# A change to a kernel

A Trainium2 kernel in raw Bass. Each change is traced through the code before it is run; then its result is given, and at the end why.

## The inputs

From the reference program:

~~~python
D_MODEL = 1024
BATCH = 1
SEQ = 1024
DEPTH = 2
HEAD_DIM = 64
N_HEADS = D_MODEL // HEAD_DIM
N_HEADS_A = N_HEADS // 2
N_HEADS_B = N_HEADS - N_HEADS_A
N_HEADS_C = N_HEADS
IDX_HEADS = 16
IDX_DIM = 64
TOPK_MAX = 256
DIL_PATTERNS = ((128, 1), (512, 4), (2048, 16))
Q_BLOCK = 128
D_FF = 2816
CONV_WIDTH = 3
P_DIM = 256
ROPE_THETA = 10000.0
EPS = 1e-6
N_EVEN = (DEPTH + 1) // 2
N_ODD = DEPTH // 2
EVEN_SPLITS = (N_HEADS_A * HEAD_DIM,) * 3 + (N_HEADS_A,) + (N_HEADS_B * HEAD_DIM,) * 3 + (IDX_HEADS * IDX_DIM, IDX_DIM, IDX_HEADS)
WIN_EVEN = int(sum(EVEN_SPLITS))
WIN_ODD = 3 * N_HEADS_C * HEAD_DIM
kernel_name = "fox_dsa_dilated_hybrid_trunk"
_drawn_inputs = setup_inputs
def setup_inputs(seed: int = 0) -> dict:
    key = jax.random.key(seed)
    ks = jax.random.split(key, 24)
    f32 = jnp.float32
    nrm = lambda k, shape, sc: jax.random.normal(k, shape, f32) * sc
    gain = lambda k, shape: 1.0 + 0.05 * jax.random.normal(k, shape, f32)
    return {
        "x": nrm(ks[0], (BATCH, SEQ, D_MODEL), 1.0),
        "p": nrm(ks[1], (DEPTH, BATCH, SEQ, P_DIM), 1.0),
        "norm_mix": gain(ks[2], (DEPTH, D_MODEL)),
        "w_in_even": nrm(ks[3], (N_EVEN, D_MODEL, WIN_EVEN), D_MODEL ** -0.5),
        "b_forget": 3.0 + 0.5 * jax.random.normal(ks[4], (N_EVEN, N_HEADS_A), f32),
        "q_norm_a": gain(ks[5], (N_EVEN, HEAD_DIM)),
        "k_norm_a": gain(ks[6], (N_EVEN, HEAD_DIM)),
        "q_norm_b": gain(ks[7], (N_EVEN, HEAD_DIM)),
        "k_norm_b": gain(ks[8], (N_EVEN, HEAD_DIM)),
        "w_in_odd": nrm(ks[9], (N_ODD, D_MODEL, WIN_ODD), D_MODEL ** -0.5),
        "q_norm_c": gain(ks[10], (N_ODD, HEAD_DIM)),
        "k_norm_c": gain(ks[11], (N_ODD, HEAD_DIM)),
        "w_out": nrm(ks[12], (DEPTH, D_MODEL, D_MODEL), 0.5 * D_MODEL ** -0.5),
        "norm_ffn": gain(ks[13], (DEPTH, D_MODEL)),
        "w_gate": nrm(ks[14], (DEPTH, D_MODEL, D_FF), D_MODEL ** -0.5),
        "w_up": nrm(ks[15], (DEPTH, D_MODEL, D_FF), D_MODEL ** -0.5),
        "conv_w": nrm(ks[16], (DEPTH, CONV_WIDTH, D_FF), CONV_WIDTH ** -0.5),
        "conv_b": nrm(ks[17], (DEPTH, D_FF), 0.02),
        "w_down": nrm(ks[18], (DEPTH, D_FF, D_MODEL), 0.5 * D_FF ** -0.5),
        "norm_ple": gain(ks[19], (DEPTH, D_MODEL)),
        "w_ple_gate": nrm(ks[20], (DEPTH, D_MODEL, D_MODEL), D_MODEL ** -0.5),
        "w_ple_proj": nrm(ks[21], (DEPTH, P_DIM, D_MODEL), 0.5 * P_DIM ** -0.5),
    }
def setup_inputs(seed=0):
    import zlib
    import numpy as np
    out = dict(_drawn_inputs(seed))
    spreads = {}
    factors = {'norm_mix': 4.154,
     'q_norm_a': 8.0,
     'k_norm_a': 8.0,
     'q_norm_b': 8.0,
     'k_norm_b': 8.0,
     'q_norm_c': 8.0,
     'k_norm_c': 8.0,
     'conv_b': 6.852,
     'norm_ple': 8.0}
    for name, (base, spread) in spreads.items():
        noise = np.random.default_rng([zlib.crc32(name.encode()), seed]).standard_normal(out[name].shape)
        drawn = base * np.exp(spread * noise) if base else spread * noise
        out[name] = __import__('jax').numpy.asarray(drawn.astype(out[name].dtype))
    for name, factor in factors.items():
        out[name] = (out[name] * factor).astype(out[name].dtype)
    return out
~~~

## The kernel

This version passes the check below. Parts that the changes do not touch are left out, as marked.

~~~python
from collections import namedtuple
from contextlib import ExitStack
import numpy as np
import concourse.bass as bass
from concourse import mybir
ALU = mybir.AluOpType
ACT = mybir.ActivationFunctionType
AX_X = mybir.AxisListType.X
F32 = mybir.dt.float32
F32R = mybir.dt.float32r
BF16 = mybir.dt.bfloat16
I32 = mybir.dt.int32
# ... lines 13 to 31 left out
TAILW = 88
KB = 1024
MERGED_AT, HI_AT, LO_AT, STRIP_AT = (32 * n * KB for n in range(4))
EXTRA_AT, SMALL_AT = 160 * KB, 172 * KB
INDEX_SRC = [3080, 3592]
HEADS_SRC = [0, 512, 1544, 2056, 1024, 2568]
ODD_VALUES = (4, 5)
def host_tables():
# ... lines 40 to 46 left out
    mult = np.zeros(dist.shape)
# ... lines 48 to 51 left out
    square = np.stack([np.eye(P), np.triu(np.ones((P, P))), np.ones((P, P)), fold]).astype(np.float32)
    bits = np.broadcast_to((1 << np.arange(30, -1, -1)).astype(np.int32), (P, 31))
    seen = (np.arange(P)[:, None] + P * np.arange(TSEL, NT)[None, :] + 1).astype(np.float32)
    return {"c_rope": rope, "c_mask": np.stack([causal, dil]), "c_square": square,
# ... lines 56 to 76 left out
    def sem(self, name):
        self.used.append(self.nc.alloc_semaphore(f"{self.name}_{name}"))
        return self.used[-1]
# ... lines 80 to 86 left out
    def __init__(self, st, xn, junk, gain, at=None):
# ... lines 88 to 90 left out
class Feed:
    def __init__(self, st, src, hi, lo, banks, ident, gain=None, norm=None, slot=lambda t: t, first=0, first_root=None, tag="f_"):
        self.src, self.hi, self.lo, self.banks, self.ident, self.gain, self.slot = src, hi, lo, banks, ident, gain, slot
        self.norm, self.first, self.first_root = norm, first, first if first_root is None else first_root
# ... lines 95 to 99 left out
    def square(self, act, t):
# ... lines 101 to 114 left out
    def scale(self, dve, t):
        n = t - self.first
# ... lines 117 to 124 left out
    def turn(self, pe, t):
        n = t - self.first
# ... lines 127 to 139 left out
    def round(self, act, t):
        for h in range(2):
            act.wait_ge(self.turned, 2 * (t - self.first) + h + 1)
            act.activation(self.hi[self.part(t, h)], self.banks[t % 2][h].rearrange("p (k n) -> p k n", n=P),
                           ACT.Copy).then_inc(self.rounded, 1)
    def rest(self, dve, t):
        for h in range(2):
            dve.wait_ge(self.rounded, 2 * (t - self.first) + h + 1)
            dve.tensor_tensor(self.lo[self.part(t, h)], self.banks[t % 2][h].rearrange("p (k n) -> p k n", n=P),
                              self.hi[self.part(t, h)].bitcast(F32), ALU.subtract).then_inc(self.rested, 1)
    def ready(self, pe, t):
        pe.wait_ge(self.rested, 2 * (t - self.first + 1))
def index_projection_stage(nc, name, x, x_src, square, square_src, gain, hi, lo, strips, tails, proj, at, tail, rope):
    S = len(strips)
# ... lines 154 to 158 left out
    ident = square[:, 0, :]
    with Stage(nc, name) as st:
# ... lines 161 to 183 left out
        def _(sp):
# ... lines 185 to 193 left out
            sp.dma_start(square[:], square_src).then_inc(square_in, 16)
# ... lines 195 to 220 left out
        def _(act):
# ... lines 222 to 224 left out
            def square(t):
                act.wait_ge(x_in[t], 16)
                feed.square(act, t)
            square(0)
            square(1)
# ... lines 230 to 232 left out
            square(2)
# ... lines 234 to 236 left out
            square(3)
            for u in range(NT * S):
                s, t = u // NT, u % NT
                if u == NT + 2:
                    for h in range(2):
                        act.wait_ge(tok_done, h + 1)
                        act.activation(tail[:, 4 * h:4 * h + 4, :], tp[:, 2 + h, 0:4 * TAILW].rearrange("p (t c) -> p t c", c=TAILW),
# ... lines 244 to 246 left out
                if s == 0 and t + 4 < NT:
                    square(t + 4)
# ... lines 249 to 278 left out
        def _(dve):
# ... lines 280 to 314 left out
            key = tail[:, :, KI_AT:KI_AT + HD].rearrange("p t (i d) -> p t i d", i=2)
# ... lines 316 to 380 left out
def projection_stage(nc, name, x, buf, ident, proj, vsplit, stats, next_head=None):
    S = len(buf.strips)
# ... lines 383 to 387 left out
    with Stage(nc, name) as st:
# ... lines 389 to 394 left out
        feed = Feed(st, x, hi, lo, [[tp[:, 2 * i + h, :] for h in range(2)] for i in range(2)], ident, buf.gain, buf.norm,
                    slot=buf.slot, first=AHEAD, first_root=ROOTS)
        n_tab_in, n_raw_in, n_step = (st.sem(n) for n in ("n_tab_in", "n_raw_in", "n_step"))
# ... lines 398 to 405 left out
        def _(sp):
            for b in range(2):
                sp.sem_inc(raw_in[b], 16 * CH // 2)
            for u in range(NT * S):
# ... lines 410 to 415 left out
                if next_head is not None and (s, t) == (S - 1, 1):
# ... lines 417 to 419 left out
                    next_head.load(sp, 0, 0, n_raw_in)
                    next_head.load_tables(sp, n_tab_in)
# ... lines 422 to 432 left out
        def _(act):
# ... lines 434 to 439 left out
            act.sem_inc(hi_ready, CH)
            for u in range(NT * S):
# ... lines 442 to 458 left out
                if s == 0 and t + 4 < NT:
                    feed.square(act, t + 4)
# ... lines 461 to 463 left out
        def _(pool):
# ... lines 465 to 476 left out
            pool.sem_inc(lo_ready, CH)
# ... lines 478 to 485 left out
            if next_head is not None:
                pool.wait_ge(filled, NT * (S - 1))
                pool.wait_ge(rstd_step, 2 * QK + 1)
                next_head.first_scaled(pool, n_raw_in, n_step)
                next_head.first_rotated(pool, n_tab_in, n_step)
# ... lines 491 to 588 left out
def output_stage(nc, name, merged, buf, hi, lo, ident, x, nxt, x_src=None):
    S = 2
# ... lines 591 to 594 left out
    with Stage(nc, name) as st:
# ... lines 596 to 602 left out
        n_raw_in = [st.sem(f"n_raw_in{b}") for b in range(2)]
# ... lines 604 to 607 left out
        def _(sp):
# ... lines 609 to 617 left out
            for b in range(2):
                for dst, src in zip(nxt.raw, nxt.sources):
                    sp.dma_start(dst[:, b, :].rearrange("p (k n) -> p k n", n=P),
                                 src[:, b * P:(b + 1) * P].rearrange("(k p) n -> p k n", p=P)).then_inc(n_raw_in[b], 16)
        @block.scalar
        def _(act):
# ... lines 624 to 627 left out
            def split_next(b):
                act.wait_ge(n_raw_in[b], 32)
# ... lines 630 to 640 left out
            for t in range(AHEAD):
                act.wait_ge(added, NT + t + 1)
                nfeed.square(act, t)
# ... lines 644 to 697 left out
def ple_stage(nc, name, x, buf, ident, nxt=None, final=None):
# ... lines 699 to 705 left out
    with Stage(nc, name) as st:
# ... lines 707 to 709 left out
        feed = Feed(st, x, hi, lo, [[tp[:, 2 * i + h, :] for h in range(2)] for i in range(2)], ident, buf.gain, buf.norm,
                    slot=buf.slot, first=AHEAD, first_root=ROOTS)
        if nxt is not None:
            nfeed = Feed(st, x, nxt.hi, nxt.lo, feed.banks, ident, nxt.gain, nxt.norm, slot=nxt.slot, tag="n_")
            n_raw_in = [st.sem(f"n_raw_in{b}") for b in range(2)]
# ... lines 715 to 723 left out
        def _(sp):
# ... lines 725 to 730 left out
            if nxt is not None:
                sp.wait_ge(lo_ready, CH)
                nxt.load(sp, 0, n_raw_in[0])
                nxt.load(sp, 1, n_raw_in[1])
                sp.wait_ge(feed.scaled, NT - AHEAD)
                nfeed.load(sp)
                for n in range(2, nxt.CH):
                    sp.wait_ge(n_lo_ready, n - 1)
                    nxt.load(sp, n, n_raw_in[n % 2])
# ... lines 740 to 745 left out
        def _(act):
# ... lines 747 to 756 left out
            for t in range(ROOTS, NT):
                feed.square(act, t)
            split(0)
            split(1)
            for i, (s, t) in enumerate(UNITS):
# ... lines 762 to 767 left out
                if nxt is not None and i >= 12:
                    n = i - 12
                    act.wait_ge(n_raw_in[n % 2], 16 * (n // 2 + 1))
                    act.activation(nxt.chunk(0, n)[0], nxt.raw[:, n % 2, :, :], ACT.Copy).then_inc(n_hi_ready, 1)
                if nxt is not None and 8 <= i < 8 + nxt.ROOTS:
                    act.wait_ge(added, i - 3)
                    nfeed.square(act, i - 8)
# ... lines 775 to 909 left out
class Staging:
    def __init__(self, st, proj, q_at, k_at, q_gain, k_gain, rstd, q_grp, k_grp, rope, decay, gains_at):
        self.fox = decay is not None
        self.proj, self.columns, self.rstd, self.groups = proj, (q_at, k_at), rstd, (q_grp, k_grp)
        self.gain_sources, self.rope, self.decay = (q_gain, k_gain), rope, decay
        place = lambda n, shape, at: st.sb(n, [P] + shape, at=at)
        self.stage = [place("stage0", [2, NT, 2, HD], STRIP_AT), place("stage1", [2, NT, 2, HD], STRIP_AT + 32 * KB)]
        self.raw = [place("raw0", [2, NT, HD], STRIP_AT + (8 if self.fox else 16) * KB), place("raw1", [2, NT, HD], STRIP_AT + 40 * KB)]
        self.xn = place("xn", [2, NT, HD], STRIP_AT + (12 if self.fox else 20) * KB)
        self.gains = place("gains", [2, HD], gains_at)
        if self.fox:
# ... lines 921 to 929 left out
    def load_tables(self, sp, arrived):
        for i, g in enumerate(self.gain_sources):
            sp.dma_start(self.gains[:, i, :], g.partition_broadcast(P)).then_inc(arrived, 16)
        if not self.fox:
# ... lines 934 to 940 left out
    def first_gained(self, pool, i, tab_in, step):
# ... lines 942 to 945 left out
        if i == 1:
            pool.tensor_copy(self.col[:, 0, :], self.decay[:, :, 0:1].rearrange("p t o -> p (t o)")).then_inc(step, 1)
# ... lines 948 to 964 left out
def attention_stage(nc, name, head, vsplit, v_at, nh, masks, merged, m_at, ident, fold, causal, mask_load=None, staged=False,
                    next_head=None, next_out=None):
    FOX, decay, rstd = head.fox, head.decay, head.rstd
# ... lines 968 to 982 left out
    with Stage(nc, name) as st:
# ... lines 984 to 1005 left out
        n_tab_in, n_raw_in, n_step = (st.sem(n) for n in ("n_tab_in", "n_raw_in", "n_step"))
# ... lines 1007 to 1036 left out
        def _(sp):
# ... lines 1038 to 1042 left out
            if not staged:
# ... lines 1044 to 1050 left out
            if next_head is not None:
                next_head.load(sp, 0, 0, n_raw_in)
                next_head.load_tables(sp, n_tab_in)
# ... lines 1054 to 1063 left out
            if next_out is not None:
                if not staged:
# ... lines 1066 to 1078 left out
        def _(pool):
# ... lines 1080 to 1082 left out
            if staged:
                pool.sem_inc(raw_in[0], 32)
            else:
                head.first_scaled(pool, raw_in[0], first_scaled)
                pool.wait_ge(first_scaled, 2)
                if FOX:
                    pool.tensor_copy(col[:, 0, :], decay[:, :, 0:1].rearrange("p t o -> p (t o)")).then_inc(first_ready, 1)
                pool.wait_ge(first_ready, 3 if FOX else 2)
            pool.sem_inc(raw_free, 1)
            pool.sem_inc(pool_step, 2)
            def body(h, b, j):
# ... lines 1094 to 1099 left out
                pool.sem_inc(raw_free, 1)
                if j is not None:
                    pool.wait_ge(turned, j * (2 * N) + (N0 + b * N))
                if FOX:
# ... lines 1104 to 1106 left out
                    pool.tensor_copy(col[:, b, :], decay[:, :, bass.ds(h, 1)].rearrange("p t o -> p (t o)")).then_inc(pool_step, 1)
# ... lines 1108 to 1117 left out
                pool.sem_inc(stage_ready, 1)
            if not staged:
# ... lines 1120 to 1124 left out
            if next_head is not None:
                next_head.first_scaled(pool, n_raw_in, n_step)
                pool.wait_ge(turned, (nh - 2) * N + N0)
                next_head.first_rotated(pool, n_tab_in, n_step)
# ... lines 1129 to 1137 left out
        def _(act):
# ... lines 1139 to 1157 left out
            def body(h, b, first, last):
                for n, item in enumerate(ITEMS):
                    if not present(item, last):
                        act.wait_ge(rounded, nth_rounded(h, item) - 1)
                        act.sem_inc(rounded, 1)
# ... lines 1163 to 1168 left out
                    for back, g in order.copies.get(item, ()):
                        if not (back and first):
# ... lines 1171 to 1188 left out
        def _(dve):
# ... lines 1190 to 1208 left out
            def row_max(h, b, g, i):
                t = ROWS[g][i]
                dve.wait_ge(s_done, row_tile(h, g, i) + 1)
                dve.sem_inc(seen, 1)
# ... lines 1213 to 1215 left out
            def body(h, b, first, last):
                for n, item in enumerate(ITEMS):
                    if item[0] == "f":
                        if item[1] == 1 and first:
                            dve.wait_ge(drained, nth_drained(h, item) - 1)
                            dve.sem_inc(drained, 1)
# ... lines 1222 to 1229 left out
                    elif not present(item, last):
                        dve.wait_ge(drained, nth_drained(h, item) - 1)
                        dve.sem_inc(drained, 1)
# ... lines 1233 to 1238 left out
                    for ahead, g, i in order.maxima.get(item, ()):
                        if not (ahead and last):
                            if FOX and i == 0 and (ahead or not first):
# ... lines 1242 to 1246 left out
            if not staged:
# ... lines 1248 to 1280 left out
        def _(pe):
# ... lines 1282 to 1319 left out
            def body(h, b, first, last):
                for n, item in enumerate(ITEMS):
                    missing = item == ("f", 1) and first
                    if missing or not present(item, last):
                        pe.wait_ge(turned, nth(h, item) - 1)
                        pe.sem_inc(turned, 1)
                    else:
# ... lines 1327 to 1330 left out
                        elif not first:
# ... lines 1332 to 1344 left out
                    for ahead, g, i in order.logits.get(item, ()):
                        if not (ahead and last):
                            if i == 0 and (ahead or not first):
                                pe.wait_ge(drained, (h + ahead - 1) * M + (M0 + TURNED_BEFORE[g] + 1))
                            if ahead or not first or EXPS_BEFORE[g][i] > 0:
                                pe.wait_ge(exp_done, (h + ahead) * 8 + EXPS_BEFORE[g][i])
                            logits(h + ahead, 1 - b if ahead else b, g, i)
                    for back, g, k in order.values.get(item, ()):
                        if not (back and first):
                            of, buf = (h - 1, 1 - b) if back else (h, b)
                            if k == 0:
                                if g == 0:
                                    pe.wait_ge(v_in[b], (h - b) * 8 + 16)
                                if not (first and g == 0):
# ... lines 1359 to 1371 left out
            if not staged:
# ... lines 1373 to 1388 left out
SELW = sel_at(NT)
NSEL = NT - TSEL
class FirstStrip:
    def __init__(self, st, w, mask, consts, b_forget):
# ... lines 1393 to 1396 left out
        self.mask = mask
# ... lines 1398 to 1403 left out
    def load_consts(self, sp):
        for dst, src in ((self.mask[:], self.consts["mask"]), (self.bits[:], self.consts["bits"]), (self.seen[:], self.consts["seen"]),
# ... lines 1406 to 1413 left out
def indexer_stage(nc, name, proj, tail, score, ident, first):
    T0 = TSEL
    QW = NSEL * P
    with Stage(nc, name) as st:
# ... lines 1418 to 1441 left out
        def _(sp):
# ... lines 1443 to 1449 left out
            first.load_consts(sp)
            for c in range(4):
                first.load(sp, c)
# ... lines 1453 to 1458 left out
        def _(pool):
            pool.memset(score, 0.0).then_inc(zeroed, 1)
        halves = [(0, 4), (4, NSEL)]
        @block.scalar
        def _(act):
# ... lines 1464 to 1480 left out
            heads(act, body, lambda c: first.split(act, c))
        @block.vector
        def _(dve):
# ... lines 1484 to 1488 left out
            def body(h, b, more):
                for t in range(T0, NT):
                    u = h * NSEL + (t - T0)
                    cols = score[:, sel_at(t):sel_at(t + 1)]
                    dve.wait_ge(relu_done, u + 1)
                    dve.sem_inc(s_free, 1)
# ... lines 1495 to 1498 left out
            dve.sem_inc(acc_done, 2)
# ... lines 1500 to 1503 left out
            dve.tensor_scalar(wi[:], tail[:, :, WI_AT:WI_AT + IDXH], SC, None, ALU.mult).then_inc(zeroed, 1)
            dve.wait_ge(zeroed, 2)
            for n in range(2):
                lo_part(0, 0, n)
            heads(dve, body)
        @block.tensor
        def _(pe):
            def turn(h, b, n):
                lo_t, hi_t = halves[n]
                if n == 0:
                    pe.wait_ge(raw_in[b], (h - b) * 8 + 16)
                pe.wait_ge(lo_done, h * 2 + (1 + n))
                pe.sem_inc(seen, 1)
                for k in range(lo_t, hi_t):
                    mm = pe.transpose(ps_t[0:HD, n, (k - lo_t) * P:(k - lo_t + 1) * P], raw[:, b, k, :], ident)
                mm.then_inc(turned, 1)
            def body(h, b, more):
                pe.wait_ge(lo_done, h * 2 + 4)
                for t in range(T0, NT):
                    u = h * NSEL + (t - T0)
                    pe.wait_ge(s_free, u + 1)
                    for at in range(0, (t + 1) * P, 512):
                        end = min(at + 512, (t + 1) * P)
                        q = q2[:, b, (t - T0) * P:(t - T0 + 1) * P]
                        pe.matmul(ps_s[:, t % 2, at:end], q, kl[:, at:end], start=True, stop=False)
                        mm = pe.matmul(ps_s[:, t % 2, at:end], q, kh[:, at:end], start=False, stop=True)
                    mm.then_inc(s_done, 1)
                    if t - T0 < 2 and more:
                        turn(h + 1, 1 - b, t - T0)
            pe.sem_inc(s_free, 2)
            for n in range(2):
                for k in range(4):
                    mm = pe.transpose(ps_t[0:HD, n, k * P:(k + 1) * P], tail[:, n * 4 + k, KI_AT:KI_AT + HD], ident)
                mm.then_inc(turned, 1)
            for n in range(2):
                turn(0, 0, n)
            pe.wait_ge(dup_in, 32)
            heads(pe, body)
def project_select_stage(nc, name, hi, lo, strips, proj, vsplit, room, stats, score, mask, tail, square, decay, first, next_head=None):
    S = len(strips)
    QK = S - 2
    G = 512 // HD
    NB = 4
    CH = 4
    kc = KD // CH
    NH = 8
    junk, above, eq = (room[:, n * SEQ:(n + 1) * SEQ] for n in range(3))
    hits = room[:, 0:SELW // 2].bitcast(BF16)
    with Stage(nc, name) as st:
        raw = first.raw
        w_hi = [first.w_hi, st.sb("w_hi", [P, KD, 512], F32R)]
        w_lo = [first.w_lo, st.sb("w_lo", [P, KD, 512], F32R)]
        out = st.sb("out", [P, 2, 512])
        vout = st.sb("vout", [P, 2, G, 2, HD], F32R)
        square_out = st.sb("square_out", [P, NB, G, HD])
        half = st.sb("half", [P, NT, G])
        f, a, lf, before = (st.sb(n, [P, NT, NH]) for n in ("f", "a", "lf", "before"))
        bias, bits, seen = first.bias, first.bits, first.seen
        thr, cand, ok = (st.sb(n, [P, NSEL], I32) for n in ("thr", "cand", "ok"))
        cnt, sign, level, want, tmp = (st.sb(n, [P, NSEL]) for n in ("cnt", "sign", "level", "want", "tmp"))
        zeros = st.sb("zeros", [P, 1])
        acc = st.ps("acc", [P, NB, 512])
        ps_d = st.ps("d", [P, NT, NH])
        raw_in, hi_ready, lo_ready, const_in = first.raw_in, first.hi_ready, first.lo_ready, first.const_in
        stored = [st.sem(f"stored{b}") for b in range(2)]
        vstored = [st.sem(f"vstored{b}") for b in range(2)]
        filled, copied, taken, rest_done, rstd_step, half_ready = (
            st.sem(n) for n in ("filled", "copied", "taken", "rest_done", "rstd_step", "half_ready"))
        gate_ready, log_step, sums_ready, sums_done, step = (
            st.sem(n) for n in ("gate_ready", "log_step", "sums_ready", "sums_done", "step"))
        n_tab_in, n_raw_in, n_step = (st.sem(n) for n in ("n_tab_in", "n_raw_in", "n_step"))
        block = st.block()
        tiles = [(t, slice(sel_at(t), sel_at(t + 1)), t - TSEL) for t in range(TSEL, NT)]
        causal = mask[:, P:2 * P]
        def strip_loop(engine, body):
            with engine.Fori(0, QK // 2) as i:
                for b in range(2):
                    body(2 * i + b, b)
            for s in range(QK, S):
                body(s, s % 2)
        @block.sync
        def _(sp):
            def load(s, c):
                sp.wait_ge(lo_ready, CH * (s - 1) + c + 1)
                sp.dma_start(raw[:, c, :, :], strips[s][c * kc * P:(c + 1) * kc * P, :]
                             .rearrange("(k p) n -> p k n", p=P)).then_inc(raw_in[c], 16)
            for b in range(2):
                sp.sem_inc(stored[b], 16)
            for s in range(S):
                for t in range(NT):
                    if s + 1 < S and t % 2 == 0:
                        load(s + 1, t // 2)
                    rows = slice(t * P, (t + 1) * P)
                    if next_head is not None and (s, t) == (S - 1, 1):
                        for b in range(2):
                            sp.wait_ge(stored[b], 16 * (NT // 2) * QK + 16)
                        sp.wait_ge(filled, NT * (S - 1))
                        next_head.load(sp, 0, 0, n_raw_in)
                        next_head.load_tables(sp, n_tab_in)
                    if s < QK:
                        sp.wait_ge(copied, NT * s + t + 1)
                        sp.dma_start(proj[rows, s * 512:(s + 1) * 512], out[:, t % 2, :]).then_inc(stored[t % 2], 16)
                    else:
                        sp.wait_ge(rest_done, NT * (s - QK) + t + 1)
                        sp.dma_start(vsplit[rows, (s - QK) * 1024:(s - QK + 1) * 1024],
                                     vout[:, t % 2, :, :, :].bitcast(F32).rearrange("p h i d -> p (h i d)")).then_inc(vstored[t % 2], 16)
            for b in range(2):
                sp.wait_ge(stored[b], 16 * (NT // 2) * QK + 16)
                sp.wait_ge(vstored[b], 16 * (NT // 2) * (S - QK))
        @block.scalar
        def _(act):
            def split(s, b, c):
                act.wait_ge(raw_in[c], s * 16 + 16)
                if not isinstance(s, int) or s >= 2:
                    act.wait_ge(filled, NT * (s - 1) + 1)
                act.activation(w_hi[b][:, c * kc:(c + 1) * kc, :], raw[:, c, :, :], ACT.Copy).then_inc(hi_ready, 1)
            def head_unit(s, t):
                act.wait_ge(filled, NT * s + t + 1)
                act.wait_ge(stored[t % 2], (s * (NT // 2) + (t // 2 + 1)) * 16)
                act.activation(out[:, t % 2, :], acc[:, t % NB, :], ACT.Copy).then_inc(copied, 1)
                for g in range(G):
                    sq = act.activation(square_out[:, t % NB, g, :], acc[:, t % NB, g * HD:(g + 1) * HD], ACT.Square,
                                        accum_out=stats[:, t, bass.ds(s * G + g, 1)])
                sq.then_inc(taken, 1)
            def value_unit(s, t):
                v = NT * (s - QK) + t
                act.wait_ge(filled, NT * s + t + 1)
                if v < 2:
                    act.wait_ge(stored[t % 2], 16 * (NT // 2) * QK + 16)
                else:
                    act.wait_ge(rest_done, v - 1)
                    act.wait_ge(vstored[t % 2], 16 * (v // 2))
                act.activation(out[:, t % 2, :], acc[:, t % NB, :], ACT.Copy).then_inc(copied, 1)
                act.activation(vout[:, t % 2, :, 0, :], acc[:, t % NB, :].rearrange("p (h d) -> p h d", d=HD),
                               ACT.Copy).then_inc(taken, 1)
            def body(s, b):
                for t in range(NT):
                    if t % 2 == 0 and (not isinstance(s, int) or s + 1 < S):
                        split(s + 1, 1 - b, t // 2)
                    if isinstance(s, int) and s >= QK:
                        value_unit(s, t)
                    else:
                        head_unit(s, t)
            act.wait_ge(gate_ready, 1)
            act.activation(a[:], f[:], ACT.Abs).then_inc(log_step, 1)
            act.wait_ge(log_step, 1)
            act.activation(a[:], a[:], ACT.Exp, scale=-1.0).then_inc(log_step, 1)
            act.wait_ge(log_step, 2)
            act.activation(a[:], a[:], ACT.Ln, bias=1.0).then_inc(log_step, 1)
            strip_loop(act, body)
        @block.gpsimd
        def _(pool):
            def low(s, b, c):
                pool.wait_ge(hi_ready, s * CH + (c + 1))
                part = (slice(None), slice(c * kc, (c + 1) * kc), slice(0, 512))
                pool.tensor_tensor(w_lo[b][part], raw[:, c, :, :], w_hi[b][part].bitcast(F32), ALU.subtract).then_inc(lo_ready, 1)
            def rstd(s, t):
                part = stats[:, t:t + 2, s * G:(s + 1) * G]
                pool.wait_ge(taken, s * NT + (t + 2 + NB))
                pool.tensor_scalar(part, part, 1.0 / HD, EPS, ALU.mult, ALU.add).then_inc(rstd_step, 1)
                pool.wait_ge(rstd_step, s * NT + (t + 1))
                pool.tensor_tensor(part, part, half[:, 0:2, :], ALU.pow).then_inc(rstd_step, 1)
            def body(s, b):
                for t in range(NT):
                    if t % 2 == 0 and (not isinstance(s, int) or s + 1 < S):
                        low(s + 1, 1 - b, t // 2)
                    if isinstance(s, int) and s >= QK:
                        pool.wait_ge(taken, NT * s + t + (1 + NB))
                        pool.tensor_tensor(vout[:, t % 2, :, 1, :], out[:, t % 2, :].rearrange("p (h d) -> p h d", d=HD),
                                           vout[:, t % 2, :, 0, :].bitcast(F32), ALU.subtract).then_inc(rest_done, 1)
                    elif t % 2 == 1:
                        rstd(s, t - 1)
                    if next_head is not None and s == S - 1:
                        if t == 2:
                            pool.wait_ge(filled, NT * (S - 1))
                            pool.wait_ge(rstd_step, QK * NT)
                            next_head.first_scaled(pool, n_raw_in, n_step)
                        if t == 4:
                            next_head.first_gained(pool, 0, n_tab_in, n_step)
                        if t == 6:
                            pool.wait_ge(sums_done, 1)
                            next_head.first_gained(pool, 1, n_tab_in, n_step)
            pool.memset(half[:], -0.5).then_inc(half_ready, 1)
            for c in range(CH):
                low(0, 0, c)
            pool.wait_ge(half_ready, 1)
            for s in range(S):
                body(s, s % 2)
        @block.vector
        def _(dve):
            n = [0]
            def link(ins):
                ins.then_inc(step, 1)
                n[0] += 1
                dve.wait_ge(step, n[0])
            def tick(ins):
                ins.then_inc(step, 1)
                n[0] += 1
            dve.wait_ge(const_in, 64)
            dve.tensor_tensor(f[:], tail[:, :, F_AT:F_AT + NH], bias[:].to_broadcast([P, NT, NH]), ALU.add).then_inc(gate_ready, 1)
            link(dve.memset(zeros[:], 0.0))
            link(dve.memset(thr[:], 0))
            for t, cols, i in tiles:
                diag = slice(cols.stop - P, cols.stop)
                w = (t + 1) * P
                link(dve.tensor_tensor(score[:, diag], score[:, diag], causal, ALU.add))
                link(dve.tensor_scalar(junk[:, 0:w], score[:, cols], 0.0, 0.0, ALU.is_ge, ALU.add, accum_out=cnt[:, i:i + 1]))
            link(dve.tensor_scalar(tmp[:], cnt[:], float(TOPK), None, ALU.is_ge))
            link(dve.tensor_scalar(sign[:], tmp[:], 2.0, -1.0, ALU.mult, ALU.add))
            link(dve.tensor_scalar(want[:], seen[:], -1.0, float(2 * TOPK - 1), ALU.mult, ALU.add))
            link(dve.tensor_tensor(want[:], want[:], tmp[:], ALU.mult))
            link(dve.scalar_tensor_tensor(want[:], seen[:], float(TOPK - 1), want[:], ALU.subtract, ALU.add))
            for t, cols, i in tiles:
                diag = slice(cols.stop - P, cols.stop)
                link(dve.tensor_scalar(score[:, cols], score[:, cols], sign[:, i:i + 1], None, ALU.mult))
                link(dve.scalar_tensor_tensor(score[:, diag], causal, 4.0, score[:, diag], ALU.mult, ALU.add))
            dve.wait_ge(log_step, 3)
            link(dve.scalar_tensor_tensor(lf[:], f[:], 0.0, a[:], ALU.min, ALU.subtract))
            link(dve.memset(before[:, 0, :], 0.0))
            for t in range(1, NT):
                link(dve.tensor_tensor(before[:, t, :], before[:, t - 1, :], lf[:, t - 1, :], ALU.add))
            dve.sem_inc(sums_ready, 1)
            for k in range(31):
                bit = bits[:, k:k + 1].to_broadcast([P, NSEL])
                link(dve.tensor_tensor(cand[:], thr[:], bit, ALU.bitwise_or))
                for t, cols, i in tiles:
                    tick(dve.tensor_scalar(hits[:, cols], score[:, cols], cand[:, i:i + 1].bitcast(F32), 0.0,
                                           ALU.is_ge, ALU.add, accum_out=cnt[:, i:i + 1]))
                dve.wait_ge(step, n[0])
                link(dve.tensor_tensor(ok[:], cnt[:], want[:], ALU.is_ge))
                link(dve.tensor_tensor(ok[:], ok[:], bit, ALU.mult))
                link(dve.tensor_tensor(thr[:], thr[:], ok[:], ALU.bitwise_or))
            dve.wait_ge(sums_done, 1)
            tick(dve.tensor_scalar(decay[:], ps_d[:], -1.0 / SCALE, None, ALU.mult))
            link(dve.tensor_tensor(level[:], sign[:], thr[:].bitcast(F32), ALU.mult))
            for t, cols, i in tiles:
                w = (t + 1) * P
                diag = slice(cols.stop - P, cols.stop)
                s, at = score[:, cols], level[:, i:i + 1]
                link(dve.tensor_scalar(s, s, sign[:, i:i + 1], None, ALU.mult))
                link(dve.scalar_tensor_tensor(score[:, diag], causal, 8.0, score[:, diag], ALU.mult, ALU.add))
                tick(dve.tensor_scalar(above[:, 0:w], s, at, 0.0, ALU.is_gt, ALU.add, accum_out=cnt[:, i:i + 1]))
                link(dve.tensor_scalar(eq[:, 0:w], s, at, None, ALU.is_equal))
                link(dve.tensor_scalar(tmp[:, i:i + 1], cnt[:, i:i + 1], -1.0, float(TOPK), ALU.mult, ALU.add))
                link(dve.tensor_tensor_scan(junk[:, 0:w], eq[:, 0:w], zeros[:].to_broadcast([P, w]), 0.0, ALU.add, ALU.add))
                link(dve.scalar_tensor_tensor(junk[:, 0:w], junk[:, 0:w], tmp[:, i:i + 1], eq[:, 0:w], ALU.is_le, ALU.mult))
                link(dve.tensor_tensor(above[:, 0:w], above[:, 0:w], junk[:, 0:w], ALU.add))
                link(dve.tensor_scalar(s, above[:, 0:w], 1.0, -NEG, ALU.subtract, ALU.mult))
        @block.tensor
        def _(pe):
            def body(s, b):
                if isinstance(s, int) and s == QK:
                    pe.wait_ge(sums_ready, 1)
                    flat = lambda z: z[:].rearrange("p t h -> p (t h)")
                    pe.matmul(flat(ps_d), square[:, 1, :], flat(lf), start=True, stop=False)
                    pe.matmul(flat(ps_d), square[:, 2, :], flat(before), start=False, stop=True).then_inc(sums_done, 1)
                for t in range(NT):
                    pe.wait_ge(taken, NT * s + (t + 1))
                    for k in range(KD):
                        if t == 0 and k % kc == 0:
                            pe.wait_ge(lo_ready, s * CH + (k // kc + 1))
                        mm = mm3(pe, acc[:, t % NB, :], hi[:, k, t * P:(t + 1) * P], lo[:, k, t * P:(t + 1) * P],
                                 w_hi[b][:, k, :], w_lo[b][:, k, :], k == 0, k == KD - 1)
                    mm.then_inc(filled, 1)
            pe.sem_inc(taken, NB)
            strip_loop(pe, body)
def ffn_stage(nc, name, x, buf, nxt, hi, lo, w_gate, w_up, w_down, conv_w, conv_b, ident):
    NG = NFB // 2
    LAST = NT - 1
    raw, w_hi, w_lo, act_f = buf.raw, buf.w_hi, buf.w_lo, buf.act_f
    with Stage(nc, name) as st:
        g = st.sb("g", [P, SEQ + P], at=EXTRA_AT)
        c = st.sb("c", [P, 2, 512], at=EXTRA_AT + 4608)
        cw = st.sb("cw", [P, 4, 32], at=EXTRA_AT + 8704)
        cw4 = st.sb("cw4", [4 * NFB, P], at=EXTRA_AT + 9216)
        a_hi = st.sb("a_hi", [P, 2, SEQ], F32R, at=STRIP_AT + 48 * KB)
        a_lo = st.sb("a_lo", [P, 2, SEQ], F32R, at=STRIP_AT + 56 * KB)
        ps_gu = st.ps("gu", [P, 2, 2, 512])
        ps_d = st.ps("d", [P, 4, 512])
        feed = Feed(st, x, hi, lo, [[ps_d[:, 2 * i + h, :] for h in range(2)] for i in range(2)], ident, buf.gain, buf.norm, first=LAST)
        nfeed = Feed(st, x, nxt.hi, nxt.lo, [[ps_gu[:, i, h, :] for h in range(2)] for i in range(2)], ident, nxt.gain, nxt.norm,
                     slot=nxt.slot, tag="n_")
        n_raw_in = [st.sem(f"n_raw_in{b}") for b in range(2)]
        n_hi_ready, n_lo_ready, n_p_in = st.sem("n_hi_ready"), st.sem("n_lo_ready"), st.sem("n_p_in")
        cw_in, cw_t, ready = st.sem("cw_in"), st.sem("cw_t"), st.sem("ready")
        raw_in = [[st.sem(f"raw_in_{n}{b}") for b in range(2)] for n in "gud"]
        w_hi_done, w_lo_done = st.sem("w_hi_done"), st.sem("w_lo_done")
        (gu_done, g_in, base_done, conv1, conv_done, gelu_done, prod_done, hi_done, lo_done, unit_free, down_done,
         added) = (st.sem(n) for n in ("gu_done", "g_in", "base_done", "conv1", "conv_done", "gelu_done", "prod_done",
                                       "hi_done", "lo_done", "unit_free", "down_done", "added"))
        block = st.block()
        @block.sync
        def _(sp):
            def load_gu(blk, b):
                for n, w in enumerate((w_gate, w_up)):
                    sp.dma_start(raw[n][:, b, :].rearrange("p (k n) -> p k n", n=P),
                                 w[:, bass.ds(blk * P, P)].rearrange("(k p) n -> p k n", p=P)).then_inc(raw_in[n][b], 16)
            def load_down(blk, b):
                sp.dma_start(raw[2][:, b, :], w_down[bass.ds(blk * P, P), :]).then_inc(raw_in[2][b], 16)
            for n in range(2):
                for b in range(2):
                    sp.sem_inc(raw_in[n][b], 16)
            sp.dma_start(cw4[0:3 * NFB, :], conv_w.rearrange("c (b p) -> (c b) p", p=P)).then_inc(cw_in, 16)
            sp.dma_start(cw4[3 * NFB:4 * NFB, :], conv_b.rearrange("(b p) -> b p", p=P)).then_inc(cw_in, 16)
            sp.wait_ge(feed.turned, 2)
# ... lines 1809 to 1819 left out
            for n in range(nxt.CH):
                if n >= 2:
                    sp.wait_ge(n_lo_ready, n - 1)
                nxt.load(sp, n, n_raw_in[n % 2])
# ... lines 1824 to 1826 left out
        def _(act):
# ... lines 1828 to 1835 left out
            def unit(grp, b, half):
# ... lines 1837 to 1848 left out
                act.sem_inc(unit_free, 1)
# ... lines 1850 to 1863 left out
            act.sem_inc(w_hi_done, 4)
            feed.square(act, LAST)
# ... lines 1866 to 1880 left out
            def square_next(t):
                act.wait_ge(added, 16 * NG - 10 + 2 * t)
                nfeed.square(act, t)
            for n in range(nxt.CH):
                if n == nxt.CH - 1:
                    act.wait_ge(lo_done, 4 * NG)
                act.wait_ge(n_raw_in[n % 2], 16 * (n // 2 + 1))
# ... lines 1888 to 1892 left out
        def _(pool):
# ... lines 1894 to 1897 left out
            pool.sem_inc(w_lo_done, 4)
# ... lines 1899 to 1909 left out
        def _(dve):
# ... lines 1911 to 1958 left out
            dve.sem_inc(conv_done, 1)
# ... lines 1960 to 1971 left out
        def _(pe):
# ... lines 1973 to 1986 left out
                                mm = mm3(pe, ps_gu[:, half, n, :], w_hi[n][:, b, k * P:(k + 1) * P], w_lo[n][:, b, k * P:(k + 1) * P],
                                         hi[:, k, cols], lo[:, k, cols], k == 0, k == KD - 1)
                            if n == 1:
                                mm.then_inc(gu_done, 1)
                            if feeding and b == 0 and half == 0 and n == 0:
                                pe.wait_ge(cw_in, 32)
                                pe.transpose(ps_gu[:, 1, 1, 0:4 * NFB], cw4[:], ident[0:4 * NFB, 0:4 * NFB]).then_inc(cw_t, 1)
                                feed.turn(pe, LAST)
                pe.wait_ge(w_lo_done, grp * 6 + 6)
                for t in range(NT):
                    if t == 0:
                        pe.wait_ge(lo_done, grp * 4 + 3)
                    if t == NT // 2:
                        pe.wait_ge(lo_done, grp * 4 + 4)
                    for n in range(2):
                        m = 2 * t + n
                        pe.wait_ge(added, grp * 16 + (m + 1))
                        for b in range(2):
                            mm = mm3(pe, ps_d[:, m % 4, :], a_hi[:, b, t * P:(t + 1) * P], a_lo[:, b, t * P:(t + 1) * P],
                                     w_hi[2][:, b, n * 512:(n + 1) * 512], w_lo[2][:, b, n * 512:(n + 1) * 512], b == 0, b == 1)
                        mm.then_inc(down_done, 1)
                    if last and 4 <= t < 4 + nxt.AHEAD:
                        nfeed.turn(pe, t - 4)
            pe.sem_inc(unit_free, 2)
            pe.sem_inc(added, 4)
            pe.sem_inc(down_done, 1)
            body(0)
            with pe.Fori(0, NG - 2) as i:
                body(i + 1)
            body(NG - 1, True)
def trunk(nc, a, out):
    proj = nc.dram_tensor("proj", (SEQ, PROJW), F32, kind="Internal").ap()
    vsplit = nc.dram_tensor("vsplit", (SEQ, 2 * D), F32, kind="Internal").ap()
    Stage.used.clear()
    with Stage(nc, "k") as top:
        x = top.sb("x", [P, NT, D])
        square = top.sb("square", [P, 4, P])
        ident = square[:, 0, :]
        fold = square[:, 3, 0:HD]
        stats = top.sb("stats", [P, NT, 32])
        Stage.zone = nc.sbuf_base
        chain_hi = top.sb("hi", [P, KD, SEQ], F32R, at=HI_AT)
        chain_lo = top.sb("lo", [P, KD, SEQ], F32R, at=LO_AT)
        w = a["w_in_odd"][0]
        heads = HeadsBuffers(top, chain_hi, chain_lo, a["norm_mix"][1], [w[:, c:c + 512] for c in range(0, 3072, 512)])
        for layer in range(2):
            L = f"l{layer}"
            even = layer == 0
            with Stage(nc, L + "mix") as mix:
                if even:
                    flat = x[:].rearrange("p t d -> p (t d)")
                    score, room = flat[:, 0:SELW], flat[:, SELW:]
                    mask = mix.sb("mask", [P, 2 * P], at=SMALL_AT - 512)
                    decay = mix.sb("decay", [P, NT, 8], at=SMALL_AT + 512)
                    with Stage(nc, L + "h") as hs:
                        tail = hs.sb("tail", [P, NT, TAILW])
                        hi = hs.sb("hi", [P, KD, SEQ], F32R)
                        lo = hs.sb("lo", [P, KD, SEQ], F32R)
                        w = a["w_in_even"][0]
                        index_projection_stage(nc, L + "qi", x, a["x"][0], square, a["c_square"].rearrange("s p c -> p s c"),
                                               a["norm_mix"][layer], hi, lo, [w[:, c:c + 512] for c in INDEX_SRC],
                                               [(F_AT, w[:, 1536:1544]), (KI_AT, w[:, 4104:4184])], proj, QI, tail, a["c_rope"])
                        recycle(nc)
                        with Stage(nc, L + "w") as ws:
                            first = FirstStrip(ws, w[:, HEADS_SRC[0]:HEADS_SRC[0] + 512], mask,
                                               {"mask": a["c_mask"][0][:, SEQ - 2 * P:SEQ], "bits": a["c_bits"], "seen": a["c_seen"]},
                                               a["b_forget"][0])
                            indexer_stage(nc, L + "idx", proj, tail, score, ident, first)
# ... lines 2055 to 2061 stand in the diff
                recycle(nc)
                merged = mix.sb("merged", [P, NT, D], at=MERGED_AT)
                out_buf = OutBuffers(mix, a["w_out"][layer])
                if even:
                    with Stage(nc, L + "b") as ds:
# ... lines 2067 to 2073 stand in the diff
                else:
                    sliding = mix.sb("sliding", [P, SEQ], at=LO_AT + 20 * KB)
                    masks = [sliding[:, SEQ - (t + 1) * P:SEQ] for t in range(NT)]
                    attention_stage(nc, L + "dil", dil, vsplit, 0, 16, masks, merged, 0, ident, fold, None,
                                    mask_load=(sliding[:], a["c_mask"][1]), staged=True, next_out=out_buf)
                recycle(nc)
            hi, lo = chain_hi, chain_lo
            with Stage(nc, L + "ff") as fs, Stage(nc, L + "pg") as gs:
                ple = PleBuffers(gs, hi, lo, a["norm_ple"][layer], a["w_ple_gate"][layer], a["w_ple_proj"][layer], a["p"][layer, 0])
                buf = FfnBuffers(fs, a["norm_ffn"][layer], a["w_gate"][layer], a["w_up"][layer])
                output_stage(nc, L + "out", merged, out_buf, hi, lo, ident, x, buf, a["x"][0] if even else None)
                recycle(nc)
                ffn_stage(nc, L + "ff", x, buf, ple, hi, lo, a["w_gate"][layer], a["w_up"][layer], a["w_down"][layer],
                          a["conv_w"][layer], a["conv_b"][layer], ident)
            recycle(nc)
            if even:
                ple_stage(nc, L + "pg", x, ple, ident, nxt=heads)
                recycle(nc)
            else:
                ple_stage(nc, L + "pg", x, ple, ident, final=out[0])
NAMES = ["x", "p", "norm_mix", "w_in_even", "b_forget", "q_norm_a", "k_norm_a", "q_norm_b", "k_norm_b",
         "w_in_odd", "q_norm_c", "k_norm_c", "w_out", "norm_ffn", "w_gate", "w_up", "conv_w", "conv_b",
         "w_down", "norm_ple", "w_ple_gate", "w_ple_proj"]
def kernel(**inputs):
    import concourse.bacc as bacc
    from concourse.bass_utils import run_bass_kernel_spmd as run
    nc = bacc.Bacc("TRN2", target_bir_lowering=False, num_devices=1)
    arrays = {f"in_{n}": np.ascontiguousarray(inputs[n]) for n in NAMES}
    arrays.update({f"in_{n}": v for n, v in host_tables().items()})
    aps = {n[3:]: nc.dram_tensor(n, v.shape, mybir.dt.from_np(v.dtype), kind="ExternalInput").ap() for n, v in arrays.items()}
    out = nc.dram_tensor("out", (1, SEQ, D), F32, kind="ExternalOutput").ap()
    trunk(nc, aps, out)
    r = run(nc, [arrays], core_ids=[0])
    return r.results[0]["out"]
~~~

## The check

Each version is built for the chip and then run in the instruction-level simulator with its race detector on. The run must end, and the outputs must be finite and agree with the reference within bounds. A version can fail by a data race, a semaphore race, a deadlock, NaN or inf, wrong values, a read of memory that it has not written, or a refusal by the build. The simulator fills memory that was never written with NaN and refuses most reads of bytes that still belong to an earlier tile.

## Change 1, to the kernel above

~~~diff
--- before.py
+++ after.py
@@ -2055,7 +2055,7 @@
                             fox = Staging(mix, proj, QA, KA, a["q_norm_a"][0], a["k_norm_a"][0], stats, QA // HD, KA // HD, None, decay,
                                           EXTRA_AT + 9 * KB)
                             project_select_stage(nc, L + "in", hi, lo, [w[:, c:c + 512] for c in HEADS_SRC], proj, vsplit, room, stats,
-                                                 score, mask, tail, square, decay, first)
+                                                 score, mask, tail, square, decay, first, fox)
                 else:
                     dil = Staging(mix, proj, 0, 1024, a["q_norm_c"][0], a["k_norm_c"][0], stats, 0, 16, a["c_rope"], None, SMALL_AT + 352)
                     projection_stage(nc, L + "in", x, heads, ident, proj, vsplit, stats, dil)
@@ -2067,7 +2067,7 @@
                         dsa = Staging(ds, proj, QB, KB_, a["q_norm_b"][0], a["k_norm_b"][0], stats, QB // HD, KB_ // HD, a["c_rope"], None,
                                       EXTRA_AT + 10 * KB)
                         attention_stage(nc, L + "foxa", fox, vsplit, 0, 8, None, merged, 0, ident, fold, mask[:, P:2 * P],
-                                        next_head=dsa)
+                                        staged=True, next_head=dsa)
                         masks = [mask[:, 2 * P - (t + 1) * P:2 * P] for t in range(TSEL)]
                         masks += [score[:, sel_at(t):sel_at(t + 1)] for t in range(TSEL, NT)]
                         attention_stage(nc, L + "dsa", dsa, vsplit, D, 8, masks, merged, 512, ident, fold, None, staged=True, next_out=out_buf)
~~~

### Trace

1. The diff, hunk by hunk.
- Hunk 1: `project_select_stage` gets `next_head=fox`. This enables one SP block (`stored`, `filled`, `n_raw_in`, `n_tab_in`; writes fox `raw0` and `gains`) and three Pool blocks at t = 2, 4, 6 of the last strip (`rstd_step`, `sums_done`, `n_step`; reads `stats` and `decay`, writes fox `xn`, `stage0`, `col`).
- Hunk 2: the `foxa` `attention_stage` gets `staged=True`. The `if not staged` blocks and the Pool prologue drop out, and `pool.sem_inc(raw_in[0], 32)` stands in.

2. Constants. `HEADS_SRC` has 6 strips, so S = 6 and QK = 4. NT = 1024/128 = 8, NB = 4, CH = 4. The new blocks run at s = 5.

3. SP block at (5, 1). Can `stored[b] >= 16*4*4 + 16 = 272` be met? One `sem_inc` of 16 plus 4 strips × 4 stores × 16 = 272, the final value, so every `proj` store has landed before `next_head.load` reads `proj`. `filled >= 40` needs the matmuls of (4, 7), which need `taken >= 40`, that is 36 ScalarE units, and strip 4 weights. Neither depends on anything SP issues after (5, 1). No cycle forms here.

4. Pool at (5, 2). The Pool loop is a Python `range`, so `s == S - 1` is a plain test. `rstd_step >= 32`: `rstd` runs 4 times a strip with 2 increments each, over 4 strips, giving 32. That closes the read of `stats`. `first_scaled` waits on `n_raw_in` in lines left out. Does SP reach (5, 1) first? It needs `rest_done >= 9` at (5, 0), which Pool gives at its own (5, 0), before t = 2. The order holds.

5. Pool at (5, 4). `first_gained(pool, 0, ...)` receives `n_tab_in`; its body for i = 0 is left out. `gains` sits at `EXTRA_AT + 9 * KB` = 169 KB, 512 bytes, below `mask` at 171.5 KB, so the two are disjoint.

6. Pool at (5, 6), the new read of `decay`.
- Reader: `pool.tensor_copy(self.col[:, 0, :], self.decay[:, :, 0:1]...)` inside `first_gained` with i = 1.
- Printed guard: `pool.wait_ge(sums_done, 1)`.
- Increment: `pe.matmul(flat(ps_d), square[:, 2, :], flat(before), ...).then_inc(sums_done, 1)`, at the start of strip 4. It signals that `ps_d` is full, not that `decay` is written.
- Writer: `tick(dve.tensor_scalar(decay[:], ps_d[:], -1.0 / SCALE, None, ALU.mult))`. It comes after the 31-trip bit loop and after VectorE's own `dve.wait_ge(sums_done, 1)`. It increments only `step`.

7. Does any chain lead from that write to Pool? VectorE in this stage increments `gate_ready`, `step` and `sums_ready`. `gate_ready` and `sums_ready` both fire before the bit loop. `step` is waited on only by VectorE (`dve.wait_ge(step, n[0])`), and `first_gained` is passed `n_tab_in` and `n_step`, not `step`. Lines 942 to 945 are left out, but the call hands them no semaphore that VectorE raises. Pool's other printed waits (`taken`, `filled`, `hi_ready`, `rstd_step`, `half_ready`) come from ScalarE, TensorE and Pool, none of which waits on VectorE beyond `gate_ready` and `sums_ready`. So the writer and the reader both hang off `sums_done` as siblings. The Trainium skill, "Trainium Architecture — The Big Picture", states that engines synchronize only through semaphores. The write and the read of `decay[:, :, 0]` are unordered on every schedule.

8. Which access comes first in time? VectorE runs 31 trips over the selected `score` columns in fp32. TSEL is left out; for TSEL = 2 the widths sum to 33 × 128 = 4224 elements, a few microseconds a trip. TensorE runs 46 units of 8 `mm3` calls at 512 columns before (5, 6); with three matmuls a call that is about 1100 matmuls, over 200 µs. The write then probably lands before the read. In that case the bytes are written and only the race detector objects. In the reverse order Pool reads `decay` before this stage writes it.

9. Placement. Fox staging uses `STRIP_AT` = 96 KB upward: `stage0` at 96, `raw0` at 104, `xn` at 108 KB. These are now written while the stage's own tiles are live. The wait `filled >= 40` suggests the strip-4 weights `w_hi[0]`/`w_lo[0]` lie there: after it only b = 1 is read. The `FirstStrip` addresses are left out, so an overlap cannot be formed.

10. Hunk 2. The removed Pool prologue carried `first_scaled`, the `decay` copy and `pool.wait_ge(first_ready, 3)`; in the passing code that copy ran after `recycle(nc)`, in a later stage than the write. `pool.sem_inc(raw_in[0], 32)` replaces two loads of 16. Later `decay` reads in `body` stay in the later stage. The other `if not staged` bodies are left out.

11. Weighing. Steps 3 and 4 close on printed counts; steps 5, 9 and 10 rest partly on unseen lines and show no fault. Step 7 is certain: a GpSimd read of `decay` with no edge from the VectorE write. A read of unwritten bytes is possible only if Pool arrives first, which step 8 makes less likely. The forecast is a data race on `decay`.

Verdict before the run: it fails with a data race (chance of passing: 7 in 100).

### Result

The version failed with a data race.

~~~text
RaceCondition: Single-core race (core 0)
READ(l0mix_decay_63) without proper synchronization with prior op WRITE(l0mix_decay_63) which is DVE instruction #593, but this READ is only synchronized with DVE instructions through #282.
Prior Instruction I-3912 : DVE TensorScalarPtr wait:S[l0in_sums_done]>=1 out=[dt.float32@l0mix_decay_63_set:[[64, 128], [1, 64]]] in=[dt.float32@l0in_d_set:[[64, 128], [1, 64]], -8] op0=AluOpType.mult reverse0=False op1=AluOpType.bypass reverse1=False apply_transpose=False is_tensor_scalar_addr=False is_scalar_tensor_tensor=False is_tensor_tensor_scan=False negate_second_output=False  update:S[l0in_step]++1
Current Instruction I-3357 :  PL TensorCopy out=[dt.float32@l0mix_col_1919_set:[[16, 128], [1, 8]]] in=[dt.float32@l0mix_decay_63_set:[[64, 128], [8, 8]]]  update:S[l0in_n_step]++1
~~~

## Trying a fix

Step 7 found it: the Pool read I-3357 follows DVE only through #282, while I-3912, #593, writes `decay` and raises only `l0in_step`. Enabling `fox` exposed the short guard. Pool needs the write's own completion; letting it raise `sums_done` to 2 supplies that without counting `step`.

~~~diff
--- before.py
+++ after.py
@@ -1682,5 +1682,5 @@
                             next_head.first_gained(pool, 0, n_tab_in, n_step)
                         if t == 6:
-                            pool.wait_ge(sums_done, 1)
+                            pool.wait_ge(sums_done, 2)
                             next_head.first_gained(pool, 1, n_tab_in, n_step)
             pool.memset(half[:], -0.5).then_inc(half_ready, 1)
@@ -1735,5 +1735,5 @@
                 link(dve.tensor_tensor(thr[:], thr[:], ok[:], ALU.bitwise_or))
             dve.wait_ge(sums_done, 1)
-            tick(dve.tensor_scalar(decay[:], ps_d[:], -1.0 / SCALE, None, ALU.mult))
+            dve.tensor_scalar(decay[:], ps_d[:], -1.0 / SCALE, None, ALU.mult).then_inc(sums_done, 1)
             link(dve.tensor_tensor(level[:], sign[:], thr[:].bitcast(F32), ALU.mult))
             for t, cols, i in tiles:
~~~

TensorE raises `sums_done` to 1 and the `decay` write, ordered after VectorE's wait for 1, raises it to 2, so Pool's read follows the write. Dropping `tick` lowers both `step` and `n[0]` by one, so later `link` counts agree. VectorE needs nothing from Pool's last strip, so no cycle forms. The remaining risk is a second fault in the staging addresses or the left-out `staged` bodies; a pass is more likely. Chance of passing: 87 in 100.

The patched version passed the check.

The run confirms that the second `sums_done` count closes the race in the simulator; the patched version was not run on a chip. It is a cure: the added count comes with the `decay` write, and both hunks of the change stay. Pool gives up its freedom to pass `t == 6` before VectorE's bit loop and that write end, which the read requires. The two hunks of the patch need each other: without the added increment the wait for 2 is never met, and without the raised wait Pool still passes on TensorE's count.

## Why change 1 failed

The rule comes from the Trainium skill, "Trainium Architecture — The Big Picture": engines order each other only through semaphores. A chip could therefore copy stale `decay` into `col` (not run).

Before the change the guard was dead code, since `next_head` was `None`, and the copy ran in the Pool prologue of the later `foxa` stage, after `recycle(nc)`.

The trace in hindsight. Steps 6 and 7 decided it: they named the reader and writer that the message reports, and the guard between them.

Step 8 undercounts: "46 units" should be 47, because Pool at (5, 6) waits for `taken` to reach 40 + 6 + 5 = 51, less the 4 that TensorE adds first; that is 1128 matmuls at three a call. Its TSEL = 2 and three matmuls a call were guesses. The message lists the write as the prior operation, so the write came first in the simulator, as step 8 expected.

Steps 4, 5, 9 and 10 rested partly on left-out lines. Step 11 wrongly puts step 4 among those that close on printed counts, since its wait on `n_raw_in` is not printed. The patched version keeps that placement and `staged=True` and passes, which settles those doubts for the simulator only.

To carry over. When a change moves a read into the stage that produces its data, check that the reader's wait is raised after the instruction that writes those bytes completes. A count that the writer itself also waits for orders the reader only after what the writer waited for; a further count, raised by the write, orders it after the write.
